# A change to a kernel

A Trainium2 kernel in raw Bass. Each change is traced through the code before it is run; then its result is given, and at the end why.

## The inputs

From the reference program:

~~~python
D_MODEL = 1024
BATCH = 1
SEQ = 512
DEPTH = 1
D_MIX = D_MODEL
A_WIDTH = D_MIX // 4
A_GROUPS = 4
A_GROUP_DIM = A_WIDTH // A_GROUPS
A_CHUNK = 128
B_WIDTH = D_MIX // 4
B_EXPAND = 64
B_HEADS = B_WIDTH // B_EXPAND
B_KDIM = B_EXPAND
B_VDIM = B_WIDTH // B_HEADS
B_FDIM = B_HEADS * B_KDIM
B_CHUNK = 128
C_WIDTH = D_MIX - A_WIDTH - B_WIDTH
C_HEAD_DIM = 64
C_HEADS = C_WIDTH // C_HEAD_DIM
C_BLOCK = 128
COL_WIDTHS = (A_WIDTH, A_WIDTH, A_WIDTH,
              B_FDIM, B_FDIM, B_WIDTH, B_WIDTH,
              C_WIDTH, C_WIDTH, C_WIDTH, C_WIDTH, C_HEADS)
D_IN = 3 * A_WIDTH + 2 * B_FDIM + 2 * B_WIDTH + 4 * C_WIDTH + C_HEADS
NORM_EPS = 1e-6
F_FLOOR = 1e-30
DEPTH_2 = 2
GRID_W = 64
BLOCK_Q = 128
EPS = 1e-6
N_BRANCH = 4
A_HEADS = 4
A_DH = 128
A_WIDTH_2 = A_HEADS * A_DH
A_CONV = 3
B_HEADS_2 = 8
B_KV = 2
B_DH = 64
B_WIDTH_2 = B_HEADS_2 * B_DH
ROPE_THETA = 10000.0
C_HEADS_2 = 8
C_DH = 64
C_WIDTH_2 = C_HEADS_2 * C_DH
C_WIN_R = 8
C_WIN_C = 16
D_HEADS = 4
def setup_inputs(seed=0):
    out = dict(first_inputs(seed))
    for name, value in second_inputs(seed + 1).items():
        if name != "x":
            out[name + "_2"] = value
    return out
def setup_inputs(seed=0):
    import zlib
    import numpy as np
    out = dict(_drawn_inputs(seed))
    spreads = {}
    factors = {'gmlp_ln_g': 8.0,
     'gmlp_ln_b': 8.0,
     'gmlp_b_s': 2.868,
     'hgrn_onorm_g': 3.458,
     'a_norm_g_2': 6.76,
     'b_qnorm_g_2': 8.0,
     'b_knorm_g_2': 8.0,
     'c_rpb_2': 51.767,
     'd_lambda_k1_2': 3.116,
     'd_subln_g_2': 4.403,
     'norm2_g_2': 2.961,
     'final_g_2': 8.186}
    for name, (base, spread) in spreads.items():
        noise = np.random.default_rng([zlib.crc32(name.encode()), seed]).standard_normal(out[name].shape)
        drawn = base * np.exp(spread * noise) if base else spread * noise
        out[name] = jnp.asarray(drawn.astype(out[name].dtype))
    for name, factor in factors.items():
        out[name] = (out[name] * factor).astype(out[name].dtype)
    return out
~~~

## The kernel

This version passes the check below. Parts that the changes do not touch are left out, as marked.

~~~python
from contextlib import ExitStack
import numpy as np
import concourse.bass as bass
from concourse import mybir
F32 = mybir.dt.float32
F32R = mybir.dt.float32r
BF16 = mybir.dt.bfloat16
U32 = mybir.dt.uint32
ACT = mybir.ActivationFunctionType
ALU = mybir.AluOpType
AX = mybir.AxisListType.X
P = 128
SEQ = 512
NT = SEQ // P
D = 1024
KD = D // P
DEPTH = 2
EPS = 1e-6
BIG = 1e30
# ... lines 20 to 22 left out
DH = 64
SCALE = DH ** -0.5
HEADS = 8
# ... lines 26 to 34 left out
GRID_R, GRID_C = 8, 64
WIN_C = 32
NAT_KEYS = GRID_R * WIN_C
NAT_C0 = (0, 8, 24, 32)
NAT_TYPE = (0, 1, 1, 2)
NAT_SHIFT = (0, 8, 16)
BIAS0 = 2 * 3 * NAT_KEYS
BIAS_W = 31 * (GRID_R - 1) + 48
# ... lines 43 to 45 left out
GATE_ROWS = 36
SPLIT_ROWS = 64 + GATE_ROWS
GATE_BANK = 5
class Block:
    def __init__(self, name, weight, row0, kchunks, col0, cols, orient, src="h", gates=False, order=None, by_tile=False, bank0=0):
        self.name, self.weight, self.row0, self.kchunks = name, weight, row0, kchunks
        self.col0, self.cols, self.orient, self.src, self.gates = col0, cols, orient, src, gates
        if gates:
            self.banks, self.bank0, self.units = 1, GATE_BANK, [(0, kchunks)]
        else:
            self.banks, self.bank0 = NT if orient == "tok" else cols // P, bank0
            self.units = [(k, 2) for k in order or range(0, kchunks, 2)]
        self.by_tile = by_tile
# ... lines 59 to 75 left out
COL2 = dict(AQ=0, AK=512, AV=1024, AO=1536, AG=2048, BQ=2064, BKV=2576, CQ=2832, CK=3344,
            CV=3856, DQ=4368, DK=4880, DV=5392, GL=5904)
def block2_dense(l):
    w = f"w_in_2:{l}"
    out = {n: Block(n, w, 0, KD, COL2[n], 512, "feat" if n in ("AQ", "AK", "CQ", "CK", "DQ", "DK") else "tok")
           for n in ("AQ", "AK", "AV", "AO", "BQ", "CQ", "CK", "CV", "DQ", "DK", "DV")}
    out["AG"] = Block("AG", w, 0, KD, COL2["AG"], 16, "feat", gates=True)
# ... lines 83 to 90 stand in the diff
        out[f"FG{f}"] = Block(f"FG{f}", f"w_ffn_gate_2:{l}", 0, KD, FFN_COL0[f], n, "feat")
        out[f"FU{f}"] = Block(f"FU{f}", f"w_ffn_up_2:{l}", 0, KD, FFN_COL0[f], n, "feat",
                               bank0=n // P if f == 0 else 0)
        for half in range(2):
            out[f"FD{f}{half}"] = Block(f"FD{f}{half}", f"w_ffn_down_2:{l}", FFN_COL0[f], n // P, 512 * half,
                                        512, "tok", "y", by_tile=half == 1 and f == len(FFN_COLS) - 1)
    return out
ORDER1 = ["BF", "FL", "BI", "CQ", "CK", "CV", "CZ", "UV", "AZ", "O0", "O1"]
# ... lines 99 to 133 left out
class Count:
# ... lines 135 to 139 left out
    def at(self, name):
        return self.seen.get(name, 0)
# ... lines 142 to 150 left out
def by_column(z):
    return z.rearrange("p (r c) -> p c r", c=GRID_C)
def column_rows(z):
    return z.rearrange("p (c r) -> p c r", r=GRID_R)
# ... lines 155 to 160 left out
def keeps_k(items, g):
    rows = row_groups(items)
# ... lines 163 to 182 left out
def build(nc, a, out):
# ... lines 184 to 189 left out
    with ctx:
        def sb(name, shape, dt=F32):
            return ctx.enter_context(nc.sbuf_tensor(name, shape, dt))
        x = sb("x", [P, NT, D])
        merged = sb("merged", [P, NT, D])
        hH = sb("hH", [P, KD, SEQ], F32R)
        hL = sb("hL", [P, KD, SEQ], F32R)
        yH = sb("yH", [P, 4, SEQ], F32R)
        yL = sb("yL", [P, 4, SEQ], F32R)
        wraw = sb("wraw", [P, RAW_SLOTS, 2 * SEQ])
        wH = sb("wH", [P, W_SLOTS, 2 * SEQ], F32R)
        wL = sb("wL", [P, W_SLOTS, 2 * SEQ], F32R)
        set1 = sb("set1", [P, 6160])
# ... lines 203 to 209 stand in the diff
        ident16 = sb("ident16", [P, P], BF16)
        causal16 = sb("causal16", [P, P], BF16)
        anti16 = sb("anti16", [P, P], BF16)
        row_sel = sb("row_sel", [P, GATE_ROWS], F32R)
        row_nm = sb("row_nm", [P, SEQ], F32R)
        nat_mask = sb("nat_mask", [P, 3, WIN_C])
        rope = sb("rope", [P, 2, NT, DH])
        small = sb("small", [P, 900])
        at = [0]
# ... lines 219 to 255 left out
        def view(t, off, shape):
# ... lines 257 to 260 left out
            names = "abcd"[:len(shape)]
            kw = {names[i]: shape[i] for i in range(len(shape))}
            return v.rearrange("p (" + " ".join(names) + ") -> p " + " ".join(names), **kw)
        xn = merged
        gflat = gbuf[:, :, :].rearrange("p t d -> p (t d)")
        yflat = ytok[:, :, :].rearrange("p t d -> p (t d)")
# ... lines 267 to 273 stand in the diff
        q1, k1, v1 = view(set1, 0, (4, SEQ)), view(set1, 2048, (4, SEQ)), view(set1, 4096, (NT, SEQ))
        v1a = view(set1, 4096, (NT, 4, P + 1))
        q2, k2, v2 = view(set2, 0, (4, SEQ)), view(set2, 2048, (4, SEQ)), view(set2, 4096, (NT, SEQ))
# ... lines 277 to 286 left out
        bank = [ctx.enter_context(nc.psum_tensor(f"bank{i}", [P, SEQ], F32)) for i in range(8)]
# ... lines 288 to 294 left out
        q_split, k_twice, k_low = ([t[:, j, :] for t in (yH, yL)] for j in range(3))
# ... lines 296 to 303 left out
        names = """
            x_tile0 x_tile1 x_tile2 x_tile3 ident_norm consts masks_ready landed0 landed1 landed2 w_hi w_lo groups free0 free1 free2 free3 free4 free5
            act_step dve_step gp_step
            one_set half_ready norm_sq norm_ms norm_sd rstd_ready gained_ready xn_ready xn2_ready tp_done tp_hi tp_free
# ... lines 308 to 314 stand in the diff
            vn_ready mix_done lam_dot lam_exp out_done a_ready y_squared low_zero
        """.split()
        S = {n: ctx.enter_context(nc.semaphore(n)) for n in names}
        landed = [S["landed0"], S["landed1"], S["landed2"]]
        free = [S[f"free{j}"] for j in range(GATE_BANK + 1)]
        block = ctx.enter_context(nc.Block())
# ... lines 321 to 385 left out
        def _(pool):
            def zeros(after):
# ... lines 388 to 390 left out
                pool.memset(k_low[1][0:DH, :].bitcast(F32), 0.0).then_inc(S["low_zero"], 1)
# ... lines 392 to 396 left out
            for j, t in enumerate((0, 1, 3)):
                src = bass.AP(tensor=a["nat_mask"].tensor, offset=16 * t * DH + DH - WIN_C - NAT_C0[t],
                              ap=[[DH, 16], [0, GRID_R], [1, WIN_C]])
                pool.dma_start(nat_mask[:, j, :], src).then_inc(S["mask_dma"], 16)
# ... lines 401 to 406 left out
            pool.wait_ge(S["y_ready"], 1)
            pool.dma_start(yflat[:, 0:D], bcast_rows(a["final_norm_g"], D)).then_inc(S["gp_step"], 16)
            for l in range(DEPTH):
# ... lines 410 to 415 left out
                for t in range(NT):
                    pool.wait_ge(free[t], cv.nth[t] + 1)
                pool.dma_start(v_rows.rearrange("(t p) n -> p t n", p=P), v1).then_inc(S["v_out"], 16)
                pool.wait_ge(S["v_out"], 16 * (l + 1))
                for j in range(7):
                    src = bass.AP(tensor=v_rows.tensor, offset=8 * j * SEQ,
                                  ap=[[SEQ, 16], [GRID_C * SEQ, GRID_R], [1, SEQ]])
# ... lines 423 to 435 stand in the diff
                    pool.wait_ge(S["mx_done"], nat0 + 32 if h < 2 else diff0 + 12 + 4 * (h - 2))
                    pool.dma_start(alibi_tables[h % 2], a["alibi"][h]).then_inc(S[f"tab_dma{h % 2}"], 16)
            pool.wait_ge(S["groups"], by_name[(DEPTH, "O0")].groups_end)
            pool.dma_start(final_g, bcast_rows(a["final_g_2"], D)).then_inc(S["gp_step"], 16)
        @block.tensor
        def _(pe):
            n = Count()
            unit = [0]
            def group(b, i, t, chunk=None):
# ... lines 445 to 448 left out
                if i == 0 and b.nth[b.bank0 + t]:
                    pe.wait_ge(free[b.bank0 + t], b.nth[b.bank0 + t])
                H, L = (hH, hL) if b.src == "h" else (yH, yL)
                vh, vl = w_views(u)
                for kk in range(kn):
                    k = k0 + kk
                    for j in (0, 1, 2) if chunk is None else (0, 2, 1):
                        if chunk is not None and j < 2:
                            pe.wait_ge(S["tp_free" if j else "tp_hi"], chunk[j] + kk + 1)
# ... lines 458 to 461 left out
                        if b.orient == "tok":
                            mm = pe.matmul(bank[t][:, 0:b.cols], act_part[:, k, t * P:(t + 1) * P], w_part[:, kk, :],
                                           start=first, stop=last)
                        else:
                            mm = pe.matmul(bank[b.bank0 + t][:, :], w_part[:, kk, t * P:(t + 1) * P], act_part[:, k, :],
# ... lines 467 to 473 stand in the diff
                    stop = len(b.units) - 2
                for i, (_, kn) in list(enumerate(b.units))[start:stop]:
                    chunk += kn
                    if fresh and not (by_chunk and i == 0):
# ... lines 478 to 483 stand in the diff
                            each[i, t]()
                    if between:
                        between(i)
                if b.by_tile:
                    for i, t in PAIR_ORDER:
                        group(b, stop + i, t)
            def transposes(src, chunks, ready, count, each=0, halves=True, banks=None):
                if count:
                    pe.wait_ge(S[ready], n(ready, count))
                for k in chunks if isinstance(chunks, tuple) else range(chunks):
                    if each:
                        pe.wait_ge(S[ready], n(ready, each))
                    i = n("tp") - 1
                    n("tp_hi", int(halves))
                    if i >= TR_BANKS:
                        pe.wait_ge(S["tp_free"], i - TR_BANKS + 1)
                    dst = bank[banks[k] if banks else SC + i % TR_BANKS]
                    for t in range(NT):
                        mm = pe.transpose(dst[:, t * P:(t + 1) * P], src[:, t, k * P:(k + 1) * P],
                                          ident[:, :])
                    mm.then_inc(S["tp_done"], 1)
            def normed(l, name, last=None, late_right=False):
# ... lines 506 to 508 left out
                for sem, count in (("tp", KD), ("tp_hi", KD), ("xn_ready", NT), ("xn2_ready", NT)):
# ... lines 510 to 515 left out
                for t in range(NT - 1):
                    pe.wait_ge(S["xn_ready"], left + t + 1)
                    for k in (0, 1, 2, 3):
                        if last and t == 0 and NORM_BANKS[k] < NT:
                            pe.wait_ge(free[NORM_BANKS[k]], last.nth[NORM_BANKS[k]] + 1)
                        turn(k, t)
                def first_right():
# ... lines 523 to 526 left out
                    if last:
                        pe.wait_ge(free[NORM_BANKS[4]], last.nth[NORM_BANKS[4]] + 1)
# ... lines 529 to 553 left out
            def softmax(items, v, side):
                i0 = n("items", len(items)) - len(items)
                nth_y = y_numbers(items, n)
                kind = items[0]["kind"]
# ... lines 558 to 560 left out
                for s in range(max(len(items) + 3, len(side))):
                    if s < len(items):
# ... lines 563 to 568 left out
                        tok = slice(it["t"] * P, (it["t"] + 1) * P)
# ... lines 570 to 667 left out
            def hgrn_level(lev):
                def level():
# ... lines 670 to 675 left out
                    for h in range(4):
# ... lines 677 to 679 left out
                        for m in range(NT):
                            tok = slice(m * P, (m + 1) * P)
# ... lines 682 to 685 left out
            def hgrn_out(*chunks):
                pe.wait_ge(S["lvl_used"], 4 * (LEVELS + 1))
                for m in chunks:
                    if m >= 2:
                        pe.wait_ge(S["ho_read"], 2 * (m - 1))
                    tok = slice(m * P, (m + 1) * P)
# ... lines 692 to 719 left out
            pe.wait_ge(S["y_done"], n.at("ys"))
# ... lines 721 to 727 left out
            for l in range(DEPTH):
# ... lines 729 to 735 left out
                pe.wait_ge(S["rows_ready"], l + 1)
# ... lines 737 to 740 left out
                mm.then_inc(S["rowt_done"], 1)
                dense(L, "AK")
                def b_transposes(i):
                    if i == 1:
                        pe.wait_ge(S["rowt_read"], l + 1)
# ... lines 746 to 749 left out
                pe.wait_ge(S["tp_free"], n.at("tp"))
# ... lines 751 to 761 left out
                pe.wait_ge(S["y_done"], n.at("ys"))
# ... lines 763 to 768 left out
                pe.wait_ge(S["v_moved"], 112 * (l + 1))
                softmax(nat_items(), None, side_groups(B("G20", "G21"), B("DV")[0]))
                dense(L, "DV", start=1, stop=3)
                pe.wait_ge(S["y_done"], n.at("ys"))
# ... lines 773 to 779 left out
                def head(h):
                    transposes(ytok, (h,), "y_ready", 0, each=1, banks=Y_BANKS)
                first = n.at("tp_hi"), n.at("tp")
# ... lines 783 to 792 stand in the diff
                    hidden = None
                    if name.startswith("FD") and name.endswith("0"):
                        banks = B("FU" + name[2])[0].banks
# ... lines 796 to 798 left out
        def _(act):
# ... lines 800 to 804 left out
            def split(u):
# ... lines 806 to 817 left out
                else:
                    width = kn * b.cols
                    A(wH[:, u % W_SLOTS, 0:width], wraw[:, u % RAW_SLOTS, 0:width], ACT.Copy).then_inc(S["w_hi"], 1)
            def ready(b, t):
                act.wait_ge(S["groups"], group_end(b, t))
            def dense(l, name, evac=None, between=None, start=0, stop=None):
                b = by_name[(l, name)]
                for i in list(range(len(b.units)))[start:stop]:
                    split(b.first_unit + i + LOOK)
                    if between:
                        between(i)
                if evac:
                    for t in range(b.banks):
                        ready(b, t)
                        evac(b, t)
# ... lines 833 to 838 stand in the diff
            def scratch_free():
                if len(taken) >= 2:
                    b, t = taken[-2]
                    act.wait_ge(free[t], b.nth[t] + 1)
            def tanh_half(b, t, cols):
                scratch_free()
                src = bank[t][:, cols]
                A(tanh_out[0][:, len(taken) % 2, 0:src.shape[1]], src, ACT.Tanh, scale=0.5).then_inc(S["tanh_ready"], 1)
                taken.append((b, t))
            def mean_square(src, dst):
                A(sflat[:, 0:SEQ], src, ACT.Square, scale=D ** -0.5, accum_out=dst).then_inc(S["norm_sq"], 1)
                act.wait_ge(S["norm_sq"], n("norm_sq"))
            def root(t):
                act.wait_ge(S["half_ready"], n("half_ready"))
                A(ss[:, t:t + 1], ss[:, t:t + 1], ACT.Sqrt, bias=ss0[:, t:t + 1]).then_inc(S["norm_sd"], 1)
            def last_rows(l, name, then=lambda t: ()):
# ... lines 855 to 857 left out
                for t in range(NT):
                    if t == NT - 1:
                        split(b.first_unit + len(b.units))
                    act.wait_ge(free[t], b.nth[t] + 1)
# ... lines 862 to 865 left out
            def hi_chunks(chunks, dst, scale, banks=None, columns=False):
                for k in chunks if isinstance(chunks, tuple) else range(chunks):
                    i = n("tp") - 1
                    act.wait_ge(S["tp_done"], i + 1)
                    src = bank[banks[k] if banks else SC + i % TR_BANKS]
                    if columns:
                        A(by_column(dst[:, k, :]), column_rows(src[:, :]), ACT.Copy).then_inc(S["tp_hi"], 1)
                    else:
                        A(dst[:, k, :], src[:, :], ACT.Copy, scale=scale(k)).then_inc(S["tp_hi"], 1)
# ... lines 875 to 882 left out
            def gates(side, s):
                if s < len(side) and side[s]:
# ... lines 885 to 887 left out
                    if i == 3 and b.name[0] == "G":
                        half = int(b.name[2])
                        ready(b, t)
                        A(gbuf[:, t, half * SEQ:(half + 1) * SEQ], bank[t][:, :], ACT.Tanh, scale=0.5).then_inc(
                            free[t], 1)
            def split_rows(items, g, q, k, blocks=(), after=None):
                for b in blocks:
                    for t in range(b.banks):
                        act.wait_ge(free[t], b.nth[t] + 1)
                (qi, half), (ki, _) = row_groups(items)[g]
                r = slice(DH * half, DH * half + DH)
                if g < 2:
# ... lines 900 to 912 stand in the diff
                ins.then_inc(S["hi_done"], 1)
            def first_rows(items, q, k, blocks, after):
                def between(i):
                    if i >= 2:
                        split_rows(items, i - 2, q, k, blocks, after)
                return between
            def softmax(items, side, q=None, k=None, extra=None):
                i0 = n("items", len(items)) - len(items)
                nth_y = y_numbers(items, n)
                kind = items[0]["kind"]
                for s in range(max(len(items) + 5, len(side))):
                    if s < len(items):
                        it, i, y = items[s], i0 + s, nth_y[s]
                        act.wait_ge(S["mx_done"], i + 1)
                        kmax, bias = it["kmax"], nm[:, i % 8:i % 8 + 1]
# ... lines 928 to 943 left out
                    if 2 <= s < len(items) + 2 and weighs(items[s - 2]):
# ... lines 945 to 948 left out
                        A(sbufPT[:, y % 2, 0:it["kmax"]], bank[TP][:, 0:it["kmax"]], ACT.Copy).then_inc(S["ptev"], 1)
# ... lines 950 to 962 left out
            for t in range(NT):
# ... lines 964 to 966 left out
                if t == 1:
                    act.wait_ge(S["rstd_ready"], 1)
                    A(xn[:, 0, SEQ:D], x[:, 0, SEQ:D], ACT.Copy, scale=rstd[:, 0:1]).then_inc(S["xn2_ready"], 1)
# ... lines 970 to 982 left out
            def gate_exp(i):
                if i == 0:
                    act.wait_ge(S["z_ready"], 1)
                    A(gflat[:, 1024:2048], gflat[:, 0:1024], ACT.Exp, scale=-1.0).then_inc(S["ez_ready"], 1)
# ... lines 987 to 1088 left out
            for l in range(DEPTH):
# ... lines 1090 to 1102 left out
                def conv_tanh(i):
# ... lines 1104 to 1106 left out
                def rows_and_conv(i):
                    if i == 0:
                        act.wait_ge(S["row_abs"], n("row_abs"))
                        step(A(row_m, row_w, ACT.Exp, scale=-1.0))
                        A(row_m, row_m, ACT.Ln, bias=1.0).then_inc(S["row_log"], 1)
# ... lines 1112 to 1114 left out
                def bkv_evac(b, t):
                    A(kraw[:, t, :], bank[t][:, 0:P], ACT.Copy)
                    A(v2b[:, t, :], bank[t][:, P:2 * P], ACT.Copy).then_inc(free[t], 1)
                def q_squares(i):
                    if i == 0:
                        conv_tanh(3)
                    if i == 1:
                        act.wait_ge(S["qk_ready"], 9 * l + 5)
                    if i in (1, 3):
                        for t in (i - 1, i):
                            if t >= 2:
                                act.wait_ge(S["sq_taken"], n("sq_taken"))
                            else:
                                act.wait_ge(free[t + 2], by_name[(L, "BQ")].nth[t + 2] + 1)
                            A(sbufS[:, t % 2, :], qraw[:, t, :], ACT.Square).then_inc(S["sq_ready"], 1)
                dense(L, "BKV", bkv_evac, between=q_squares)
                n("sq_taken", 2)
                def squares(i):
                    if i == 0:
                        act.wait_ge(free[NT - 1], by_name[(L, "BKV")].nth[NT - 1] + 1)
                        A(sbufPT[:, 0, :], gflat[:, 2048:2560], ACT.Square).then_inc(S["sq_ready"], 1)
                        act.wait_ge(S["ms_ready"], n("ms_ready"))
                        A(st40, st40, ACT.Sqrt).then_inc(S["sd_ready"], 1)
                    elif i == 1:
                        act.wait_ge(S["rowt_read"], l + 1)
                        A(mcol, mcol, ACT.Exp).then_inc(S["mcol_ready"], 1)
                dense(L, "AK", copy_to(lambda t: k1[:, t, :]), between=squares)
                def av_between(i):
                    if i == 1:
                        for k in range(4):
                            c = n("tp") - 1
                            act.wait_ge(S["tp_done"], c + 1)
                            A(q2[:, k, :], bank[SC + c % TR_BANKS][:, :], ACT.Copy).then_inc(S["tp_free"], 1)
# ... lines 1148 to 1158 left out
                dense(L, "AV", lambda b, t: A(v1a[:, t, :, 0:P], bank[t][:, :].rearrange("p (h d) -> p h d", h=4),
                                              ACT.Copy).then_inc(free[t], 1), between=av_between)
                for s in range(36):
                    c, j = s // 4, s % 4
                    if c < 8:
                        i, h, back = 32 * l + s, c // 2, c % 2
                        lo, hi = (0, (j + 1) * P) if back else (j * P, SEQ)
                        act.wait_ge(S["mb_done"], i + 1)
                        if i >= 2:
                            act.wait_ge(S["p_done"], i - 1)
                        if s < 2:
                            act.wait_ge(S["qk_ready"], 9 * l + 8 + s)
                        col = j * 8 + back * 4 + h
                        A(sbufS[:, i % 2, lo:hi], bank[TP][:, lo:hi], ACT.Exp, bias=wcol[:, col:col + 1]).then_inc(
                            S["e_done"], 1)
                    gates(side_groups(B("G00", "G01"), B("CQ")[0]), s)
                def ln_squares(i):
                    if i == 2:
                        act.wait_ge(S["ms_ready"], n("ms_ready"))
                        A(mflat[:, 0:2048], yflat, ACT.Square).then_inc(S["sq_ready"], 1)
                def ln_roots(i):
# ... lines 1180 to 1190 stand in the diff
                softmax(gqa_items(), side_groups(B("G10", "G11"), B("DQ")[0]), q2, k2b)
                dense(L, "DQ", start=1, stop=3)
                hi_chunks(4, yH, lambda k: 1.0)
                dense(L, "DQ", copy_to(lambda t: q2[:, t, :]), start=3)
                dense(L, "U10")
                dense(L, "U11")
                dense(L, "DK", copy_to(lambda t: k2[:, t, :]), first_rows(nat_items(), q1, k1, B("CK"), B("U11")[0]))
                softmax(nat_items(), side_groups(B("G20", "G21"), B("DV")[0]), q1, k1)
# ... lines 1199 to 1205 left out
                def head_roots(heads):
                    act.wait_ge(S["ms_ready"], n("ms_ready"))
                    ms = st32[:, 0:16].rearrange("p (t h) -> p t h", h=4)[:, :, heads]
                    A(ms, ms, ACT.Sqrt).then_inc(S["sd_ready"], 1)
                def drain(s):
                    if s == 33:
                        head_roots(slice(0, 3))
                    elif s == 35:
                        hi_chunks((0,), yH, lambda k: g_sub[l], Y_BANKS)
                softmax(diff_items(), side_groups(B("G30", "G31"), done=1, idle=DIFF_IDLE), q2, k2, drain)
# ... lines 1216 to 1223 stand in the diff
                    left = A(x[:, t, 0:SEQ], x[:, t, 0:SEQ], ACT.Copy, scale=rstd[:, t:t + 1])
                    left.then_inc(S["left_ready"], 1)
                    if t == NT - 1:
# ... lines 1227 to 1230 left out
                for name in ffn_order():
# ... lines 1232 to 1235 left out
                    elif name[:2] == "FU":
                        def fu_evac(b, t):
                            act.wait_ge(free[b.bank0 + t], b.nth[b.bank0 + t] + 1)
                            A(yH[:, t, :], sbufS[:, t % 2, :], ACT.Copy).then_inc(S["hid_hi"], 1)
# ... lines 1240 to 1248 left out
        def _(dve):
# ... lines 1250 to 1254 left out
            def split(u):
# ... lines 1256 to 1270 left out
                else:
                    width = kn * b.cols
                    V.tensor_tensor(wL[:, u % W_SLOTS, 0:width], wraw[:, u % RAW_SLOTS, 0:width],
                                    wH[:, u % W_SLOTS, 0:width].bitcast(F32), ALU.subtract).then_inc(S["w_lo"], 1)
            def ready(b, t):
                dve.wait_ge(S["groups"], group_end(b, t))
            def evacuated(b, t):
                dve.wait_ge(free[t], b.nth[t] + 1)
            def dense(l, name, evac=None, between=None, start=0, stop=None):
                b = by_name[(l, name)]
                for i in list(range(len(b.units)))[start:stop]:
                    split(b.first_unit + i + LOOK)
                    if between:
                        between(i)
                if evac:
                    for t in range(b.banks):
                        ready(b, t)
                        evac(b, t)
# ... lines 1289 to 1294 left out
                def between(i):
                    if i == 0:
                        for t in range(NT):
                            evacuated(b, t)
                            half_square(t, 0)
                            if gain is not None:
                                left = x[:, t, 0:SEQ]
                                V.tensor_tensor(left, left, gain, ALU.mult).then_inc(S["gained_ready"], 1)
# ... lines 1303 to 1310 left out
                def between(i):
                    for t in (2, 3):
                        evacuated(b, t)
                        half_square(t, 0)
                    for t in range(NT if gain else 0):
                        left = x[:, t, 0:SEQ]
                        V.tensor_tensor(left, left, final_g[:, 0:SEQ], ALU.mult)
# ... lines 1318 to 1331 left out
            def last_rows(l, name, each=xn_rows, between=None):
                b = by_name[(l, name)]
                dense(l, name, between=between, stop=len(b.units) - 1)
                def add(t):
                    ready(b, t)
                    right = x[:, t, SEQ:D]
                    V.tensor_tensor(right, right, bank[t][:, :], ALU.add).then_inc(free[t], 1)
# ... lines 1339 to 1347 left out
            def lo_chunks(chunks, hi, lo, scale, banks=None, columns=False):
                for k in chunks if isinstance(chunks, tuple) else range(chunks):
                    i = n("tp") - 1
                    dve.wait_ge(S["tp_hi"], n("tp_hi"))
                    src = bank[banks[k] if banks else SC + i % TR_BANKS]
                    if columns:
                        V.tensor_tensor(by_column(lo[:, k, :]), column_rows(src[:, :]),
                                        by_column(hi[:, k, :].bitcast(F32)), ALU.subtract).then_inc(S["tp_free"], 1)
                        continue
                    V.scalar_tensor_tensor(out=lo[:, k, :], in0=src[:, :], scalar=scale(k),
                                           in1=hi[:, k, :].bitcast(F32), op0=ALU.mult, op1=ALU.subtract).then_inc(
                        S["tp_free"], 1)
# ... lines 1360 to 1372 left out
            def silu(dst, src, b, t):
# ... lines 1374 to 1376 left out
                V.scalar_tensor_tensor(out=dst, in0=tanh_out[0][:, slot, 0:src.shape[1]], scalar=1.0, in1=src,
                                       op0=ALU.add, op1=ALU.mult).then_inc(free[t], 1)
            def residual(half):
                def evac(b, t):
                    V.tensor_tensor(x[:, t, half * SEQ:(half + 1) * SEQ], x[:, t, half * SEQ:(half + 1) * SEQ],
                                    bank[t][:, :], ALU.add).then_inc(free[t], 1)
                return evac
            def log_sigmoid(f, tmp, e):
                V.scalar_tensor_tensor(out=tmp, in0=f, scalar=-1.0, in1=f, op0=ALU.mult, op1=ALU.max).then_inc(
                    S["row_abs"], 1)
                dve.wait_ge(S["row_log"], n("row_log"))
                then(V.scalar_tensor_tensor(out=f, in0=f, scalar=0.0, in1=e, op0=ALU.min, op1=ALU.subtract))
# ... lines 1389 to 1393 left out
                        col.unsqueeze(2).to_broadcast([P, groups, w]))
            def split_rows(items, g, q, k):
# ... lines 1396 to 1408 stand in the diff
                else:
                    ins = V.tensor_tensor(q_split[g % 2][other, :], q[r, qi, :], q_split[g % 2][r, :].bitcast(F32),
                                          ALU.subtract)
                if not keeps_k(items, g):
                    ins = V.tensor_tensor(k_low[g % 2][r, :], k[r, ki, :], k_twice[g % 2][r, :].bitcast(F32),
                                          ALU.subtract)
                ins.then_inc(S["split_done"], 1)
            def first_rows(items, q, k):
                def between(i):
                    if i >= 2:
                        split_rows(items, i - 2, q, k)
                return between
            def nat_table(h, kinds):
# ... lines 1422 to 1429 stand in the diff
                if kinds[-1] == 2:
                    ins.then_inc(S["table_ready"], 1)
                    dve.wait_ge(S["table_ready"], n("table_ready"))
            def softmax(l, items, side, q=None, k=None, extra=None):
                i0 = n("items", len(items)) - len(items)
                nth_y = y_numbers(items, n)
                a0 = n.at("a_ready")
                kind = items[0]["kind"]
                for s in range(max(len(items) + 4, len(side) + 1)):
# ... lines 1439 to 1453 left out
                    if s < len(items):
                        it, i, y = items[s], i0 + s, nth_y[s]
                        kmax, lowest = it["kmax"], nm[:, i % 8:i % 8 + 1]
                        if kind == "diff" and it["comp"] == 0 and it["t"] == 0:
                            dve.wait_ge(S[f"tab_dma{it['h'] % 2}"], n(f"tab{it['h'] % 2}", 16))
# ... lines 1459 to 1480 left out
                    if 1 <= s <= len(items) and items[s - 1]["comp"] == 1:
# ... lines 1482 to 1487 left out
                        V.scalar_tensor_tensor(out=sbufS[:, y % 3, :], in0=sbufS[:, y % 3, :], scalar=c,
                                               in1=first_p[:, j, :], op0=ALU.mult, op1=ALU.add).then_inc(
                            S["a_ready"], 1)
# ... lines 1491 to 1498 stand in the diff
                        b, u, _ = side[s]
                        split(b.first_unit + u + LOOK)
            def merge(l, br, half):
                gate = by_name[(l, f"G{br}{half}")]
                def evac(b, t):
                    evacuated(gate, t)
                    cols = slice(half * SEQ, (half + 1) * SEQ)
                    if br == 0:
                        V.scalar_tensor_tensor(out=merged[:, t, cols], in0=gbuf[:, t, cols], scalar=1.0,
                                               in1=bank[t][:, :], op0=ALU.add, op1=ALU.mult).then_inc(free[t], 1)
                        return
                    V.scalar_tensor_tensor(out=sbufS[:, t % 2, :], in0=gbuf[:, t, cols], scalar=1.0,
                                           in1=bank[t][:, :], op0=ALU.add, op1=ALU.mult).then_inc(free[t], 1)
# ... lines 1512 to 1519 stand in the diff
            def first_rows_xn(t):
                reciprocal_root(t, ss)
# ... lines 1522 to 1531 left out
            def constants_part(i):
                if i == 1:
# ... lines 1534 to 1545 left out
                    V.tensor_tensor(lb, lbt, lbt, ALU.subtract).then_inc(S["lam_dot"], 1)
# ... lines 1547 to 1559 left out
            def bf_evac(b, t):
                if t < 2:
                    silu(qs[:, t, :], bank[t][:, :], b, t)
                else:
                    ins = V.tensor_scalar(gflat[:, (t - 2) * SEQ:(t - 1) * SEQ], bank[t][:, :], -80.0, None, ALU.max)
                    ins.then_inc(free[t], 1)
# ... lines 1566 to 1571 left out
            def fl_evac(b, t):
                V.memset(row_one, 1.0)
                V.tensor_scalar(row_c, bank[b.bank0][0:8, :], bf_col[0:8, :], None, ALU.add).then_inc(free[b.bank0], 1)
                evacuated(b, b.bank0)
                V.scalar_tensor_tensor(out=row_tmp, in0=row_c, scalar=-1.0, in1=row_c, op0=ALU.mult,
                                       op1=ALU.max).then_inc(S["row_abs"], 1)
# ... lines 1578 to 1593 left out
            def summed_gates(i):
# ... lines 1595 to 1613 left out
                elif i == 2:
# ... lines 1615 to 1617 left out
                    for c in range(8):
                        tok = slice(c * P, (c + 1) * P)
# ... lines 1620 to 1729 left out
                    V.tensor_tensor(v_g, v_g, mean, ALU.subtract).then_inc(S["ms_ready"], 1)
# ... lines 1731 to 1806 left out
            for l in range(DEPTH):
# ... lines 1808 to 1855 left out
                        V.tensor_scalar(row_m, row_m, -1.0, 85.0, ALU.mult, ALU.min).then_inc(S["rows_ready"], 1)
# ... lines 1857 to 1922 left out
                        V.tensor_scalar(st40, st40, 1.0 / DH, EPS, ALU.mult, ALU.add).then_inc(S["ms_ready"], 1)
# ... lines 1924 to 1978 left out
                            V.tensor_scalar(dst, src[:, 0:P], hden[:, 2:3], None, ALU.mult).then_inc(S["hh_done"], 1)
# ... lines 1980 to 1988 left out
                        V.tensor_tensor(y_g, y_g, mean, ALU.subtract).then_inc(S["ms_ready"], 1)
                def ln_scales(i):
                    if i == 0:
                        dve.wait_ge(S["sq_ready"], n("sq_ready"))
# ... lines 1993 to 1995 left out
                    elif i == 2:
                        dve.wait_ge(S["sd_ready"], n("sd_ready"))
# ... lines 1998 to 2000 left out
                def ao_evac(b, t):
# ... lines 2002 to 2004 left out
                    V.tensor_tensor(z, z, r, ALU.mult).then_inc(S["y_ready"], 1)
# ... lines 2006 to 2019 left out
                if l == 0:
                    dve.wait_ge(S["mask_dma"], 48)
# ... lines 2022 to 2036 left out
                def head_means(heads, squares):
                    dve.wait_ge(S["y_squared"], 4 * NT * l + squares)
                    ms = by_head(st32, heads)
                    V.tensor_scalar(ms, ms, 1.0 / P, EPS, ALU.mult, ALU.add).then_inc(S["ms_ready"], 1)
                def head_scales(heads):
                    dve.wait_ge(S["sd_ready"], n("sd_ready"))
# ... lines 2043 to 2045 left out
                def scaled_head(h):
                    z = ytok[:, :, h * P:(h + 1) * P]
                    r = by_head(st32b, slice(h, h + 1)).to_broadcast([P, NT, P])
                    V.tensor_tensor(z, z, r, ALU.mult).then_inc(S["y_ready"], 1)
# ... lines 2050 to 2059 left out
                lo_chunks((0,), yH, yL, lambda k: g_sub[l], Y_BANKS)
                head_means(slice(3, 4), 4 * NT)
                lo_chunks((1,), yH, yL, lambda k: g_sub[l], Y_BANKS)
                head_scales(slice(3, 4))
# ... lines 2064 to 2073 stand in the diff
                    right = x[:, t, SEQ:D]
                    V.scalar_tensor_tensor(out=right, in0=right, scalar=rstd[:, t:t + 1], in1=final_g[:, SEQ:D],
                                           op0=ALU.mult, op1=ALU.mult).then_inc(S["right_ready"], 1)
                for name in ffn_order():
# ... lines 2078 to 2081 left out
                    elif name[:2] == "FU":
                        def hid_lo(t):
                            dve.wait_ge(S["hid_hi"], n("hid_hi"))
                            V.tensor_tensor(yL[:, t, :], sbufS[:, t % 2, :], yH[:, t, :].bitcast(F32),
                                            ALU.subtract).then_inc(S["hid_ready"], 1)
                        def fu_evac(b, t):
                            if t >= 2:
                                dve.wait_ge(S["hid_ready"], n.at("hid_hi"))
# ... lines 2090 to 2105 left out
def constants():
# ... lines 2107 to 2113 left out
    nat = np.where(inside[:, ::-1], f(0), f(-BIG)).astype(f)
    tok = np.arange(SEQ)
# ... lines 2116 to 2132 left out
def laid_out(inputs):
# ... lines 2134 to 2145 left out
    rows = np.zeros((DEPTH, GATE_ROWS, 2), gb.dtype)
# ... lines 2147 to 2171 left out
~~~

## The check

Each version is built for the chip and then run in the instruction-level simulator with its race detector on. The run must end, and the outputs must be finite and agree with the reference within bounds. A version can fail by a data race, a semaphore race, a deadlock, NaN or inf, wrong values, a read of memory that it has not written, or a refusal by the build. The simulator fills memory that was never written with NaN and refuses most reads of bytes that still belong to an earlier tile. The race detector takes semaphore waits and drains, with what follows from them, as order. Queue order serves between TensorE's matmuls and transposes, except in the row-tile case below; on another engine it does not order a compute instruction's write after an earlier compute instruction's read, whatever the distance. It also counts as data races, when nothing orders them, two engines on one PSUM bank and 32-partition quadrant, reads included; two matmuls from different row tiles of one tiling mode into one bank and quadrant; and two Pool instructions in which different Q7 cores both read or both write the same 16 partitions, the cores being counted from each operand's start partition. A wait on an engine's compute instruction covers its earlier compute instructions. Most reads of SBUF or PSUM bytes last written under another tensor's name are refused, padding included.

## Change 1, to the kernel above

~~~diff
--- before.py
+++ after.py
@@ -83,8 +83,8 @@
     out["BKV"] = Block("BKV", w, 0, KD, COL2["BKV"], 256, "tok")
     for b in range(4):
         for half in range(2):
-            out[f"G{b}{half}"] = Block(f"G{b}{half}", w, 0, KD, COL2["GL"] + 1024 * b + 512 * half, 512, "tok")
-            out[f"U{b}{half}"] = Block(f"U{b}{half}", f"w_up_{'abcd'[b]}_2:{l}", 0, 4, 512 * half, 512, "tok", "y")
+            out[f"G{b}{half}"] = Block(f"G{b}{half}", w, 0, KD, COL2["GL"] + 1024 * b + 512 * half, 512, "feat")
+            out[f"U{b}{half}"] = Block(f"U{b}{half}", f"w_up_{'abcd'[b]}_2:{l}", 0, 4, 512 * half, 512, "feat", "y")
     for half in range(2):
         out[f"O{half}"] = Block(f"O{half}", f"w_out_2:{l}", 0, KD, 512 * half, 512, "tok", by_tile=half == 1)
     for f, n in enumerate(FFN_COLS):
@@ -203,7 +203,7 @@
         set2 = sb("set2", [P, 6144])
         gbuf = sb("gbuf", [P, NT, D])
         ytok = sb("ytok", [P, NT, SEQ])
-        tab = sb("tab", [P, BIAS0 + BIAS_W])
+        tab = sb("tab", [P, BIAS0 + 2 * BIAS_W])
         sbufS = sb("sbufS", [P, 3, SEQ])
         sbufPT = sb("sbufPT", [P, 2, SEQ])
         ident = sb("ident", [P, P])
@@ -267,7 +267,7 @@
         tflat = tab[:, :]
         nat_tables = [[tab[:, NAT_KEYS * (3 * i + j):NAT_KEYS * (3 * i + j + 1)] for j in range(3)] for i in range(2)]
         alibi_tables = [tab[:, TABW * i:TABW * (i + 1)] for i in range(2)]
-        bias_rows = tab[:, BIAS0:BIAS0 + BIAS_W]
+        bias_rows = [tab[:, BIAS0 + BIAS_W * i:BIAS0 + BIAS_W * (i + 1)] for i in range(2)]
         sflat = sbufS[:, 0:2, :].rearrange("p t d -> p (t d)")
         ptflat = sbufPT[:, :, :].rearrange("p t d -> p (t d)")
         mflat = merged[:, :, :].rearrange("p t d -> p (t d)")
@@ -308,7 +308,7 @@
             left_ready right_ready
             sc_done hi_done split_done mx_done ex_done pt_done ptev pv_done y_done
             tab_dma0 tab_dma1 bias_dma table_ready mask_dma v_out v_moved mb_done e_done qk_done p_done o_done hh_done
-            sq_ready ms_ready sd_ready conv_done conv_tanh qk_ready row_abs row_log rows_ready rowt_done rowt_read mcol_ready
+            sq_ready ms_ready sd_ready conv_done conv_tanh merged_ready merged_hi merged_lo qk_ready row_abs row_log rows_ready rowt_done rowt_read mcol_ready
             tanh_ready ropeq_ready y_ready hid_hi hid_ready
             z_ready ez_ready ln_ready lb_ready d_ready ed_ready lvl_ready lvl_done lvl_used
             ke_ready keT_done keT_read upd_done st_ready ho_done ho_read late gin gsq gin2 sq_taken
@@ -423,13 +423,13 @@
                     pool.dma_start((v2 if j % 2 else v1)[:, j // 2, :], src).then_inc(S["v_moved"], 16)
                 pool.wait_ge(S["mx_done"], gqa0 + 1)
                 for h in range(HEADS):
-                    if h == 1:
+                    if h == 2:
                         zero_halves("U11")
-                    if h:
-                        pool.wait_ge(S["table_ready"], HEADS * l + h)
+                    if h >= 2:
+                        pool.wait_ge(S["table_ready"], HEADS * l + h - 1)
                     off = l * (RPB_LEN + 2 * RPB_PAD) + RPB_PAD + RPB_LEN - 1 - RPB_HEAD * h - 14 * 31 - 46
                     src = bass.AP(tensor=a["rpb_rev"].tensor, offset=off, ap=[[1, 16], [31, GRID_R], [1, BIAS_W]])
-                    pool.dma_start(bias_rows, src).then_inc(S["bias_dma"], 16)
+                    pool.dma_start(bias_rows[h % 2], src).then_inc(S["bias_dma"], 16)
                 for h in range(4):
                     if h == 2:
                         zero_halves("U21")
@@ -467,7 +467,7 @@
                                            start=first, stop=last)
                 mm.then_inc(S["groups"], 1)
             def dense(l, name, fresh=0, between=None, start=0, stop=None, each=None, hidden=None,
-                      by_chunk=None):
+                      by_chunk=None, gated=None):
                 b = by_name[(l, name)]
                 chunk = n.at("tp") - fresh + sum(kn for _, kn in b.units[:start])
                 if b.by_tile:
@@ -478,6 +478,8 @@
                         pe.wait_ge(S["tp_free"], chunk)
                     if hidden is not None:
                         pe.wait_ge(S["hid_ready"], hidden + chunk - n.at("tp"))
+                    if gated is not None:
+                        pe.wait_ge(S["merged_lo"], gated + chunk - n.at("tp"))
                     for t in range(b.banks):
                         group(b, i, t, by_chunk if (i, t) == (0, 0) else None)
                         if each and (i, t) in each:
@@ -783,10 +785,8 @@
                 head(0)
                 head(1)
                 dense(L, "U30", 2, each={(0, 1): lambda: head(2), (0, 2): lambda: head(3)}, by_chunk=first)
-                dense(L, "U31", each={(0, 2): lambda: transposes(merged, (0, 1), "y_ready", NT),
-                                      (0, 3): lambda: transposes(merged, (2, 3), None, 0)})
-                dense(L, "O0", 4, each={(1, 0): lambda: transposes(merged, (4, 5), "y_ready", NT),
-                                        (1, 2): lambda: transposes(merged, (6, 7), None, 0)})
+                dense(L, "U31")
+                dense(L, "O0", gated=KD * l)
                 dense(L, "O1")
                 normed(L, "FG0", B("O1")[0])
                 for name in ffn_order()[1:]:
@@ -833,6 +833,10 @@
             def copy_to(dst):
                 def evac(b, t):
                     A(dst(t), bank[t][:, 0:b.cols] if b.orient == "tok" else bank[t][:, :], ACT.Copy).then_inc(free[t], 1)
+                return evac
+            def columns_to(dst):
+                def evac(b, t):
+                    A(column_rows(dst(t)), by_column(bank[t][:, :]), ACT.Copy).then_inc(free[t], 1)
                 return evac
             taken = []
             tanh_out = [sbufPT]
@@ -900,13 +904,8 @@
                     act.wait_ge(S["groups"], after.groups_end)
                 else:
                     act.wait_ge(S["sc_done"], n.at("items") - len(items) + NT * (g - 1))
-                if items[0]["kind"] == "nat":
-                    A(column_rows(q_split[g % 2][r, :]), by_column(q[r, qi, :]), ACT.Copy)
-                    A(column_rows(k_twice[g % 2][0:DH, :]), by_column(k[r, ki, :]), ACT.Copy)
-                    A(column_rows(k_twice[g % 2][DH:P, :]), by_column(k[r, ki, :]), ACT.Copy).then_inc(S["hi_done"], 1)
-                    return
                 ins = A(q_split[g % 2][r, :], q[r, qi, :], ACT.Copy,
-                        scale=1.0 if items[0]["kind"] == "diff" else SCALE)
+                        scale=1.0 if items[0]["kind"] in ("nat", "diff") else SCALE)
                 if not keeps_k(items, g):
                     A(k_twice[g % 2][0:DH, :], k[r, ki, :], ACT.Copy)
                     ins = A(k_twice[g % 2][DH:P, :], k[r, ki, :], ACT.Copy)
@@ -1180,11 +1179,11 @@
                     if i == 1:
                         act.wait_ge(S["ms_ready"], n("ms_ready"))
                         A(st32[:, 0:16], st32[:, 0:16], ACT.Sqrt).then_inc(S["sd_ready"], 1)
-                dense(L, "CQ", copy_to(lambda t: q1[:, t, :]), ln_squares, start=1)
+                dense(L, "CQ", columns_to(lambda t: q1[:, t, :]), ln_squares, start=1)
                 dense(L, "AO", lambda b, t: tanh_half(b, t, slice(0, SEQ)), ln_roots)
                 dense(L, "CK", stop=3)
                 hi_chunks(4, yH, lambda k: g_anorm[l][:, k:k + 1])
-                dense(L, "CK", copy_to(lambda t: k1[:, t, :]), start=3)
+                dense(L, "CK", columns_to(lambda t: k1[:, t, :]), start=3)
                 dense(L, "U00")
                 dense(L, "U01")
                 dense(L, "CV", copy_to(lambda t: v1[:, t, :]), first_rows(gqa_items(), q2, k2b, (), B("U01")[0]))
@@ -1216,8 +1215,16 @@
                 hi_chunks((1,), yH, lambda k: g_sub[l], Y_BANKS)
                 head_roots(slice(3, 4))
                 dense(L, "U30", between=lambda i: hi_chunks((2, 3), yH, lambda k: g_sub[l], Y_BANKS) if i == 0 else None)
-                dense(L, "U31", between=lambda i: hi_chunks((0, 1, 2, 3), hH, lambda k: 0.5) if i == 0 else None)
-                dense(L, "O0", between=lambda i: hi_chunks((4, 5, 6, 7), hH, lambda k: 0.5) if i == 1 else None)
+                def gated_hi(half):
+                    def between(i):
+                        if i == 0:
+                            for t in range(NT):
+                                act.wait_ge(S["merged_ready"], n("merged_ready"))
+                                A(hH[:, NT * half + t, :], merged[:, t, half * SEQ:(half + 1) * SEQ], ACT.Copy,
+                                  scale=0.5).then_inc(S["merged_hi"], 1)
+                    return between
+                dense(L, "U31", between=gated_hi(0))
+                dense(L, "O0", between=gated_hi(1))
                 last_rows(L, "O1")
                 def left_out(t):
                     act.wait_ge(S["rstd_ready"], 5 * NT + 1 + t + 1)
@@ -1396,13 +1403,6 @@
                 (qi, half), (ki, _) = row_groups(items)[g]
                 r, other = slice(DH * half, DH * half + DH), slice(DH * (1 - half), DH * (1 - half) + DH)
                 dve.wait_ge(S["hi_done"], n("hi_done"))
-                if items[0]["kind"] == "nat":
-                    V.tensor_tensor(column_rows(q_split[g % 2][other, :]), by_column(q[r, qi, :]),
-                                    column_rows(q_split[g % 2][r, :].bitcast(F32)), ALU.subtract)
-                    V.tensor_tensor(column_rows(k_low[g % 2][r, :]), by_column(k[r, ki, :]),
-                                    column_rows(k_twice[g % 2][r, :].bitcast(F32)), ALU.subtract).then_inc(
-                        S["split_done"], 1)
-                    return
                 if items[0]["kind"] in ("gqa", "fox"):
                     ins = V.scalar_tensor_tensor(out=q_split[g % 2][other, :], in0=q[r, qi, :], scalar=SCALE,
                                                  in1=q_split[g % 2][r, :].bitcast(F32), op0=ALU.mult, op1=ALU.subtract)
@@ -1422,8 +1422,8 @@
                 if kinds[0] == 0:
                     dve.wait_ge(S["bias_dma"], n("bias", 16))
                 for j in kinds:
-                    bias = bass.AP(tensor=bias_rows.tensor, offset=bias_rows.offset + NAT_SHIFT[j],
-                                   ap=[list(bias_rows.ap[0]), [1, WIN_C], [31, GRID_R]])
+                    rows = bias_rows[h % 2]
+                    bias = bass.AP(tensor=rows.tensor, offset=rows.offset + NAT_SHIFT[j], ap=[list(rows.ap[0]), [1, WIN_C], [31, GRID_R]])
                     ins = V.scalar_tensor_tensor(out=column_rows(nat_tables[h % 2][j]), in0=bias, scalar=1.0 / SCALE,
                                                  in1=nat_mask[:, j, :].unsqueeze(2).to_broadcast([P, WIN_C, GRID_R]),
                                                  op0=ALU.mult, op1=ALU.add)
@@ -1491,8 +1491,8 @@
                         n("a_ready")
                     if s % NT == 2 and NT < s < len(items) - NT:
                         split_rows(items, s // NT + 1, q, k)
-                    if kind == "nat" and s % NT == 3 and s + 1 < len(items):
-                        nat_table(s // NT + 1, (0, 1, 2))
+                    if kind == "nat" and s % NT in (0, 3) and s // NT + 1 < HEADS:
+                        nat_table(s // NT + 1, (0,) if s % NT == 0 else (1, 2))
                     if extra:
                         extra(s)
                     if s < len(side) and side[s] and side[s][2] == 1:
@@ -1512,8 +1512,18 @@
                     evacuated(b, t)
                     add = V.tensor_tensor(merged[:, t, cols], merged[:, t, cols], sbufS[:, t % 2, :], ALU.add)
                     if br == 3:
-                        add.then_inc(S["y_ready"], 1)
+                        add.then_inc(S["merged_ready"], 1)
                 return evac
+            def gated_lo(half):
+                def between(i):
+                    if i == 0:
+                        for t in range(NT):
+                            dve.wait_ge(S["merged_hi"], n("merged_hi"))
+                            k = NT * half + t
+                            V.scalar_tensor_tensor(out=hL[:, k, :], in0=merged[:, t, half * SEQ:(half + 1) * SEQ],
+                                                   scalar=0.5, in1=hH[:, k, :].bitcast(F32), op0=ALU.mult,
+                                                   op1=ALU.subtract).then_inc(S["merged_lo"], 1)
+                return between
             def first_squares(t):
                 dve.wait_ge(S[f"x_tile{t}"], 16)
                 half_square(t, 1)
@@ -2064,10 +2074,8 @@
                 scaled_head(3)
                 dense(L, "U30", merge(L, 3, 0),
                       lambda i: lo_chunks((2, 3), yH, yL, lambda k: g_sub[l], Y_BANKS) if i == 0 else None)
-                dense(L, "U31", merge(L, 3, 1),
-                      lambda i: lo_chunks((0, 1, 2, 3), hH, hL, lambda k: 0.5) if i == 0 else None)
-                dense(L, "O0", residual(0),
-                      lambda i: lo_chunks((4, 5, 6, 7), hH, hL, lambda k: 0.5) if i == 1 else None)
+                dense(L, "U31", merge(L, 3, 1), gated_lo(0))
+                dense(L, "O0", residual(0), gated_lo(1))
                 last_rows(L, "O1", between=left_squares(B("O0")[0]))
                 def right_out(t):
                     reciprocal_root(t, ss)
~~~

### Trace

1. The diff, in order.
 - `block2_dense`: G and U blocks go from "tok" to "feat"; weights, columns and kchunks stay.
 - `tab` grows by `BIAS_W`; `bias_rows` becomes two views.
 - Semaphores `merged_ready`, `merged_hi`, `merged_lo` are added.
 - Pool: the bias DMA of head h goes to `bias_rows[h % 2]`; the `table_ready` wait starts at h = 2 with count h-1; `zero_halves("U11")` moves to h = 2.
 - PE `dense`: a `gated` wait. The transposes of `merged` in U31 and O0 go; O0 gets `gated=KD * l`.
 - ACT: `columns_to` for CQ and CK; `split_rows` loses its nat branch; `gated_hi` replaces `hi_chunks`.
 - DVE: `split_rows` loses its nat branch; `nat_table` reads `bias_rows[h % 2]` and is called in two parts; `merge` increments `merged_ready`; `gated_lo` replaces `lo_chunks`.

2. Block shapes. For "feat", `banks = cols // P` = 4, the same as NT. U has units (0,2),(2,2), G four units. The matmul becomes `w_part[:, kk, t * P:(t + 1) * P]` against `act_part[:, k, :]`, writing [128, 512] fp32, one bank. Bank t then holds features 512*half + 128*t to +127 over 512 tokens. Gate and up block share that layout, so `gbuf[:, t, cols]` and `bank[t]` match in `merge`. Value question closed.

3. `merged` to `hH`. `hH[:, NT * half + t, :]` takes `merged[:, t, half * SEQ:(half + 1) * SEQ]`. For half 1, t = 2 this is chunk 6, features 768 to 895, the rows O0 reads at k = 6. Scale 0.5 is on both high and low parts. The layout agrees.

4. Gated counts. Layer l: DVE increments `merged_lo` 8 times. In PE O0, `fresh` is 0, so chunk minus `n.at("tp")` is 2, 4, 6, 8; waits are 8l+2 to 8l+8. Unit 0 reads chunks 0 and 1, unit 3 chunks 6 and 7. `merged_ready` also rises by 8, `merged_hi` by 8, each waited one by one. The old transposes, `hi_chunks` and `lo_chunks` all drop eight per layer, so the `tp` counts stay equal on the three engines. `y_ready` loses eight increments and PE loses both `n` steps of 4. Any further counting in unseen lines is unknown.

5. Could this cycle? ACT U31 i = 0 waits for four `merged_ready`, produced by DVE's U30 evacuation, which precedes DVE's U31. DVE U31 i = 0 then waits `merged_hi`, which ACT supplies. ACT O0 i = 0 waits for U31's evacuation, which needs PE U31, not O0. PE O0 units 0 and 1 need only half 0. The later splits come after ACT's gated copies of half 1. No cycle appears.

6. Reuse of `hH` and `hL`. G31 was read by PE before U30; the U30 evacuation waits on U30 groups, and a wait on a PE instruction covers earlier ones. `merged_ready` carries that to ACT, `merged_hi` to DVE. PE's `merged_lo` wait covers ACT's `hH` write through DVE's wait on `merged_hi`. `xn` aliases `merged`: DVE waits its own later `free` increments in `left_squares`, and its `merged_hi` waits cover ACT's reads of `merged`. Ordered.

7. Nat columns. `columns_to` writes `column_rows(dst)` from `by_column(bank)`, so q1 and k1 are stored column-major and the plain split copies them. Scale is 1.0 for nat on ACT, and DVE takes the `else` subtract. `keeps_k` for nat is in left-out lines; eight heads in distinct row halves give no printed ground for reuse. Operand forms are legal: ACT reads fp32 PSUM and writes SBUF.

8. Space. Bytes per partition: x, merged, hH, hL, gbuf 81920; yH, yL, ytok 24576; set1 and set2 49216; tab (1536 + 530) * 4 = 8264; sbufS and sbufPT 10240; the rest 9504. Sum 183720. `RAW_SLOTS` and `W_SLOTS` are left out; with 3 (three `landed` semaphores) and 2 they add 12288 + 16384, giving 212392, or 212448 with rows padded to 32 bytes. About 208 KiB (about 212,800) is usable, so that fits; other slot counts cannot be confirmed.

9. Table slots. `nat_table(1, (0,))` runs at s = 0, kinds (1, 2) at s = 3; s = 24 and 27 build table 7; s = 28 gives 8 and stops. Kind 0 of head h+1 overwrites kind 0 of head h-1, which only tile 0 uses (`NAT_TYPE`), last at item 4h-4, four items before s = 4h. Kinds 1 and 2 keep their old place. `table_ready` rises only for `kinds[-1] == 2`, once a head.

10. Row reuse. DMA h = 2 writes `bias_rows[0]` after `table_ready` 8l+1, so table 0 has finished reading. DMA h = 7 waits for 8l+6, table 5 done. Does a bias row get overwritten while read? These waits close that. The alibi DMAs wait for nat0+32, after all tables.

11. Do the bias DMAs' completions stay distinguishable? Before, h = 1 waited `table_ready` HEADS*l + 1, and table 0 had waited `bias_dma` at 16, so DMA 0 had landed before DMA 1 was issued. Now h = 0 and h = 1 run after the single wait `mx_done` gqa0 + 1:
`pool.dma_start(bias_rows[h % 2], src).then_inc(S["bias_dma"], 16)`
with nothing between; `zero_halves("U11")` comes only at h = 2. Both are in flight on one semaphore. In layer 0 table 0 does `dve.wait_ge(S["bias_dma"], n("bias", 16))`, which is 16, out of a possible 32.

12. Following that wait: the Trainium skill's DMA page says each of up to 16 engines posts its own +1, nothing orders DMAs across engines, and with two DMAs in flight on one semaphore a wait for the first's total can pass on the second's increments. Eight increments from DMA 0 and eight from DMA 1 meet 16. Table 0 may then read a part of `bias_rows[0]` not yet landed. The same holds in layer 1 with 144. Later, DMA 2 needs only table 0 finished, so it can be in flight beside DMA 1 while table 1 waits for 32: again mixed. By contrast, `v_moved` and `mask_dma` wait only for totals of 112 per layer and 48.

13. Weighing. The gated path, column layout and slot rotation hold on the printed lines. The certain fault is that the `bias_dma` waits at 16 and 32 can be met by different DMAs' increments, whatever the timing. The data race on `bias_rows[0]` follows from it as a consequence. The forecast is a semaphore race, first at table 0 of layer 0.

Verdict before the run: it fails with a semaphore race (chance of passing: 12 in 100).

### Result

The version failed with a semaphore race.

~~~text
SemaphoreRace: DVE (I-21588) waits for semaphore $147 bias_dma >= 16, which can be met by Pool (I-914) (incremented it to 16) and also by Pool (I-915) (incremented it to 32): on hardware the wait may pass after either.
~~~

## Trying a fix

Steps 11 and 12 found this fault: DVE's first `bias_dma` wait, for 16, is the message's $147 wait, and Pool I-914 and I-915 are the DMAs of heads 0 and 1. Each row buffer needs its own semaphore, as `tab_dma0` and `tab_dma1` have; that keeps both DMAs in flight.

~~~diff
--- before.py
+++ after.py
@@ -308,5 +308,5 @@
             left_ready right_ready
             sc_done hi_done split_done mx_done ex_done pt_done ptev pv_done y_done
-            tab_dma0 tab_dma1 bias_dma table_ready mask_dma v_out v_moved mb_done e_done qk_done p_done o_done hh_done
+            tab_dma0 tab_dma1 bias_dma0 bias_dma1 table_ready mask_dma v_out v_moved mb_done e_done qk_done p_done o_done hh_done
             sq_ready ms_ready sd_ready conv_done conv_tanh merged_ready merged_hi merged_lo qk_ready row_abs row_log rows_ready rowt_done rowt_read mcol_ready
             tanh_ready ropeq_ready y_ready hid_hi hid_ready
@@ -430,5 +430,5 @@
                     off = l * (RPB_LEN + 2 * RPB_PAD) + RPB_PAD + RPB_LEN - 1 - RPB_HEAD * h - 14 * 31 - 46
                     src = bass.AP(tensor=a["rpb_rev"].tensor, offset=off, ap=[[1, 16], [31, GRID_R], [1, BIAS_W]])
-                    pool.dma_start(bias_rows[h % 2], src).then_inc(S["bias_dma"], 16)
+                    pool.dma_start(bias_rows[h % 2], src).then_inc(S[f"bias_dma{h % 2}"], 16)
                 for h in range(4):
                     if h == 2:
@@ -1421,5 +1421,5 @@
             def nat_table(h, kinds):
                 if kinds[0] == 0:
-                    dve.wait_ge(S["bias_dma"], n("bias", 16))
+                    dve.wait_ge(S[f"bias_dma{h % 2}"], n(f"bias{h % 2}", 16))
                 for j in kinds:
                     rows = bias_rows[h % 2]
~~~

DMA h+2 is issued only after `table_ready` shows table h finished, and table h waited for its own semaphore first. Each semaphore thus has one DMA in flight and rises by 64 per layer. Layer 1 starts behind `mx_done`, after tables 6 and 7. One more semaphore is needed; likely no left-out line uses the old name. The larger risk is a second fault in the column layout, the gated path or the space total, which the early stop may have hidden. Chance of passing: 80 in 100.

The patched version passed the check.

The pass confirms the cure: the message is gone, and no second fault shows in the gated path, the column layout or the space total. The patched version was not run on a chip. Both bias DMAs may still be in flight together, so nothing of the change is given up except one more semaphore. That no left-out line uses the old name was a guess, and the build bears it out. No other printed place needs mending.

## Why change 1 failed

The deciding rule is in the Trainium skill's DMA page: up to 16 engines post their +1 independently, so a wait for one DMA's total can pass early when two DMAs in flight share the semaphore. It was observed on trn2 as stale data. Before the change, head 1's DMA first waited for `table_ready`, so DMA 0 had landed. A chip could build table 0 from rows not yet landed (not run).

The trace in hindsight. The forecast was right, and steps 11 and 12 decided it. Rechecked: the layer 1 wait of 144 (128 + 16), the `gated` waits 8l+2 to 8l+8, and the 183720 bytes before the weight buffers. Step 8 guessed the slot counts, step 7 left `keeps_k` to unseen lines, and step 6 rested partly on `left_squares`, whose definition line is left out. The pass of the patched version settles for the check the doubts on gated path, column layout, table slots and space, since that version keeps them all.

To carry over. When a second buffer lets two DMAs be in flight where a wait once kept them apart, check whether they still increment one semaphore that a consumer waits on for less than their joint total; on this chip the engines' increments mix.
